# A change to a kernel

A Trainium2 kernel in Tile. Each change is traced through the code before it is run; then its result is given, and at the end why.

## The inputs

From the reference program:

~~~python
D_MODEL = 1024
BATCH = 1
SEQ = 256
DEPTH = 2
POOL_WINDOWS = (2, 4, 8, 16)
POOL_GROUP = D_MODEL // 8
POOL_WIDTH = POOL_GROUP * len(POOL_WINDOWS)
SSM_D_INNER = D_MODEL
SSM_HEAD_DIM = 64
SSM_HEADS = SSM_D_INNER // SSM_HEAD_DIM
SSM_GROUPS = 2
SSM_STATE = 128
SSM_CONV = 4
SSM_CHUNK = 128
SSM_CONV_DIM = SSM_D_INNER + 2 * SSM_GROUPS * SSM_STATE
EVEN_IN = POOL_WIDTH + SSM_D_INNER + SSM_CONV_DIM + SSM_HEADS
EVEN_MIX = POOL_WIDTH + SSM_D_INNER
FOX_HEADS = 8
FOX_HEAD_DIM = 64
FOX_WIDTH = FOX_HEADS * FOX_HEAD_DIM
MLA_HEADS = 8
MLA_NOPE = 64
MLA_ROPE = 32
MLA_V = 64
MLA_Q_RANK = 512
MLA_KV_RANK = 256
ROPE_THETA = 10000.0
ODD_IN = 3 * FOX_WIDTH + FOX_HEADS + MLA_Q_RANK + MLA_KV_RANK + MLA_ROPE
ODD_MIX = FOX_WIDTH + MLA_HEADS * MLA_V
ATTN_BLOCK = 128
D_FF = -(-8 * D_MODEL // (3 * 256)) * 256
DEEPNORM_ALPHA = (2 * DEPTH) ** 0.25
DEEPNORM_BETA = (8 * DEPTH) ** -0.25
N_EVEN = (DEPTH + 1) // 2
N_ODD = DEPTH // 2
LN_EPS = 1e-5
RMS_EPS = 1e-6
def setup_inputs(seed=0):
    out = dict(first_inputs(seed))
    for name, value in second_inputs(seed + 1).items():
        if name != "x":
            out[name + "_2"] = value
    return out
def setup_inputs(seed=0):
    import zlib
    import numpy as np
    out = dict(_drawn_inputs(seed))
    spreads = {}
    factors = {'pool_scale': 3.017,
     'conv_b': 8.0,
     'q_norm_w': 8.0,
     'kv_norm_w': 7.732,
     'norm_gains_2': 4.045}
    for name, (base, spread) in spreads.items():
        noise = np.random.default_rng([zlib.crc32(name.encode()), seed]).standard_normal(out[name].shape)
        drawn = base * np.exp(spread * noise) if base else spread * noise
        out[name] = jnp.asarray(drawn.astype(out[name].dtype))
    for name, factor in factors.items():
        out[name] = (out[name] * factor).astype(out[name].dtype)
    return out
~~~

## The kernel

This version passes the check below. Parts that the changes do not touch are left out, as marked.

~~~python
import heapq
import math
import numpy as np
import concourse.bass as bass
import concourse.tile as tile
from concourse import mybir
from concourse._compat import with_exitstack
F32 = mybir.dt.float32
F32R = mybir.dt.float32r
AF = mybir.ActivationFunctionType
OP = mybir.AluOpType
AX = mybir.AxisListType
PSUM = bass.MemoryType.PSUM
P = 128
D = 1024
ALPHA = 4 ** 0.25
LN_EPS = 1e-5
RMS_EPS = 1e-6
NEG = -1e30
FREE = ("pt", "pm")
WARM = 6
RAW_FIXED, RAW_BUFS, HL_BUFS = 3, 6, 10
RESERVE = 3000
ROWS, PG, PT, PO, HT = 4, 3, 3, 2, 4
PASSES = 1
HORIZON, URGENT, LAZY, LAZY_STEP = 40.0, 3.0, 45.0, 36.0
SIZE = {"F": 14840, "R": 30176, "S0": 2048, "S1": 2048, "T": 4096}
SLOTS = {
# ... lines 29 to 36 left out
DYN = {"F": (RAW_FIXED * 1024, SIZE["F"]), "R": (24576, SIZE["R"]), "T": (0, SIZE["T"])}
class Pair:
    def __init__(self, h, l):
        self.h, self.l = h, l
    def __getitem__(self, idx):
        return Pair(self.h[idx], self.l[idx])
class Tile:
    def __init__(self, space, shape, tag, bufs):
        self.space, self.shape, self.tag, self.bufs = space, list(shape), tag, bufs
        self.size = int(np.prod(shape[1:]))
        self.log, self.uses = [], 0
class View:
    def __init__(self, t, idx, p, steps=()):
        self.t, self.idx, self.p, self.steps = t, idx, p, steps
        self.shape = [p[1] - p[0]] + list(idx.shape)
    def __getitem__(self, key):
        key = key if isinstance(key, tuple) else (key,)
        a, b, _ = key[0].indices(self.shape[0])
        return View(self.t, self.idx[key[1:]], (self.p[0] + a, self.p[0] + b), self.steps + (("g", key),))
    def to_broadcast(self, shape):
        return View(self.t, np.broadcast_to(self.idx, shape[1:]), self.p, self.steps + (("b", shape),))
    def rearrange(self, pattern, **kw):
        lhs, rhs = (s.strip() for s in pattern.split("->"))
        if "(" in lhs:
            a, b = lhs[lhs.index("(") + 1:lhs.index(")")].split()
            n = self.idx.shape[0]
            shape = (kw[a], n // kw[a]) if a in kw else (n // kw[b], kw[b])
        else:
            shape = (-1,)
        return View(self.t, self.idx.reshape(shape), self.p, self.steps + (("r", pattern, kw),))
    def real(self, ap):
        for s in self.steps:
            if s[0] == "g":
                ap = ap[s[1]]
            elif s[0] == "b":
                ap = ap.to_broadcast(s[1])
            else:
                ap = ap.rearrange(s[1], **s[2])
        return ap
    def mask(self):
        if self.t.space == "P":
            return -1
        m = np.zeros(self.t.size, bool)
        m[self.idx.ravel()] = True
        return int.from_bytes(np.packbits(m).tobytes(), "big")
# ... lines 82 to 84 left out
class Program:
    TABLE = {AF.Exp: "exp", AF.Silu: "silu"}
    def __init__(self):
        self.ops, self.tags, self.lazy = [], {}, None
        for e in ("tensor", "vector", "scalar", "gpsimd", "sync"):
            setattr(self, e, Engine(self, e))
    def tile(self, shape, dtype, tag, bufs=1, space=None):
        t = Tile(space or ("R" if dtype == F32R else "F"), shape, tag, bufs)
        t.tag = tag or f"#{len(self.tags)}"
        self.tags.setdefault(t.tag, []).append(t)
        return View(t, np.arange(t.size).reshape(shape[1:]), (0, shape[0]))
# ... lines 96 to 154 left out
    def lag(self, a, b):
        if a.eng == b.eng:
            return 0.0 if a.eng == "tensor" else 0.13
        if b.eng == "tensor":
            return 0.27 if a.eng == "scalar" else 0.21
        return 0.2 if a.eng == "tensor" or b.eng == "gpsimd" else 0.14
# ... lines 161 to 177 left out
        t, at = 0.0, {}
# ... lines 179 to 194 left out
    def run(self):
# ... lines 196 to 205 left out
        for o in self.ops:
            o.wait = len(o.deps)
            if not o.wait:
                heapq.heappush(heaps[o.eng], (o.due, o.i))
        self.mem = {k: Arena(*v) for k, v in DYN.items()}
# ... lines 211 to 213 left out
        while len(done) < len(self.ops):
# ... lines 215 to 226 left out
            while again:
# ... lines 228 to 232 left out
                for e, heap in heaps.items():
# ... lines 234 to 272 left out
                    for s in o.succ:
                        s = self.ops[s]
                        s.ready = max(s.ready, o.end + self.lag(o, s))
                        s.wait -= 1
                        if not s.wait:
                            heapq.heappush(pending[s.eng], (s.ready, s.i))
                            heapq.heappush(events, s.ready)
# ... lines 280 to 288 left out
    def stuck(self, heaps):
        for e, h in heaps.items():
            for due, i in sorted(h)[:4]:
                o = self.ops[i]
                print(e, o.fn, i, round(due, 1), [(t.tag, t.size, t.at) for t in o.tiles])
        print({k: v.holes for k, v in self.mem.items()}, self.banks, self.live)
        raise RuntimeError("no order")
# ... lines 296 to 338 left out
    def release(self, t):
        self.live[t.tag] -= 1
        if t.space == "P":
            self.banks.append(t.at[1])
        elif t.at in self.busy:
            self.busy.discard(t.at)
        elif t.space != "D":
            self.mem[t.at[0]].free(t.at[1], t.size)
    def emit(self, ctx, tc):
        nc = tc.nc
        order = self.order()
        sb = ctx.enter_context(tc.tile_pool(name="sb", bufs=1))
        pp = ctx.enter_context(tc.tile_pool(name="ps", bufs=1, space=PSUM))
        dp = ctx.enter_context(tc.tile_pool(name="dr", bufs=1, space=bass.MemoryType.DRAM))
        base = {"F": sb.tile([P, SIZE["F"]], F32, name="f"), "R": sb.tile([P, SIZE["R"]], F32R, name="r")}
        bank = [pp.tile([P, 512], F32, name=f"bank{i}") for i in range(8)]
        dram, turn = {}, {}
        def real(v):
            if not isinstance(v, View):
                return v
            t = v.t
            space, at = t.at
            if space == "D":
                if t not in dram:
                    dram[t] = dp.tile(t.shape, F32, name=f"dram_{t.tag}")
                return v.real(dram[t])
            if space == "P":
                ap = bank[at][:, 0:t.size]
            else:
                if space not in ("F", "R") and turn.get(space) != t.space:
                    turn[space] = t.space
                    base[space] = sb.tile([P, SIZE[space]], F32 if t.space == "F" else F32R, tag=space,
                                          name=f"{space}_{t.space}")
                ap = base[space][:, at:at + t.size]
            if len(t.shape) > 2:
                names = "abcd"[:len(t.shape) - 1]
                ap = ap.rearrange(f"p ({' '.join(names)}) -> p {' '.join(names)}", **dict(zip(names, t.shape[1:])))
            return v.real(ap[:t.shape[0]])
        with tc.manual_schedule():
            for o in order:
                o.ins = getattr(getattr(nc, o.eng), o.fn)(*[real(v) for v in o.args], **{k: real(v) for k, v in o.kw.items()})
class Arena:
    def __init__(self, a, b):
        self.holes = [(a, b - a)]
    @staticmethod
    def up(n):
        return (n + 7) // 8 * 8
    def take(self, n):
        n = self.up(n)
        for a, s in reversed(self.holes) if n <= 64 else self.holes:
            if s >= n:
                i = self.holes.index((a, s))
                at = a + s - n if n <= 64 else a
                self.holes[i:i + 1] = [(a if n <= 64 else a + n, s - n)] if s > n else []
                return at
        return None
    def free(self, a, n):
        out = []
        for h in sorted(self.holes + [(a, self.up(n))]):
            if out and sum(out[-1]) == h[0]:
                out[-1] = (out[-1][0], out[-1][1] + h[1])
            else:
                out.append(h)
        self.holes = out
class Engine:
    def __init__(self, program, name):
        self._p, self._n = program, name
    def __getattr__(self, fn):
        def call(*args, **kw):
            self._p.record(self._n, fn, args, kw)
        return call
class Build:
    def __init__(self, prog, A):
        self.nc, self.A = prog, A
        nc = self.nc
        self.x = self.tile([P, 2, D], tag="x")
        for s in range(2):
            nc.sync.dma_start(self.x[:, s, :], A["x"][s * P:(s + 1) * P, :])
        warm = self.tile([P, P], tag="warm")
# ... lines 418 to 421 left out
        self.ident = self.tile([P, P], tag="ident")
        nc.gpsimd.memset(self.ident, 0.0)
        nc.gpsimd.affine_select(self.ident, self.ident, pattern=[[-1, P]], compare_op=OP.not_equal, fill=1.0,
                                base=0, channel_multiplier=1)
        self.upper = self.tile([P, P], tag="upper")
        nc.vector.memset(self.upper, 1.0)
        self.lower_r = self.tile([P, P], F32R, tag="lower_r")
        nc.gpsimd.affine_select(self.lower_r, self.upper, pattern=[[-1, P]], compare_op=OP.is_gt, fill=0.0,
                                base=0, channel_multiplier=1)
        nc.gpsimd.affine_select(self.upper, self.upper, pattern=[[1, P]], compare_op=OP.is_ge, fill=0.0,
                                base=0, channel_multiplier=-1)
        self.ones_r = self.tile([P, P], F32R, tag="ones_r")
        nc.vector.tensor_scalar(self.ones_r, self.ident, 0.0, 1.0, op0=OP.mult, op1=OP.add)
        self.mhalf = self.tile([P, 1], tag="mhalf")
        nc.vector.memset(self.mhalf, -0.5)
        self.cols = self.tile(list(A["cols"].shape), tag="cols")
        nc.sync.dma_start(self.cols, A["cols"])
        self.brow = self.tile([P, A["brow"].shape[1]], tag="brow")
        nc.sync.dma_start(self.brow, self.bcast(A["brow"], 0, A["brow"].shape[1]))
        self.mods = nc.tile([6, D], F32, "mods", 1, "D")
        self.sc = self.tile([P, 8], tag="sc")
    def tile(self, shape, dtype=F32, tag=None, bufs=1, space=None):
        return self.nc.tile(shape, dtype, tag, bufs, space)
    def bcast(self, src, off, n):
        return bass.AP(tensor=src.tensor, offset=src.offset + off, ap=[[0, P], [1, n]])
    def small(self, n):
        return self.tile([P, n])
    def row(self, i):
        t = self.tile([P, D], tag="row", bufs=ROWS)
        self.nc.sync.dma_start(t, self.bcast(self.A["rows"], i * D, D))
        return t
    def mm_bank(self):
        return self.tile([P, 512], tag="pm", bufs=4, space="P")
    def g_bank(self):
        return self.tile([P, 512], tag="pg", bufs=PG, space="P")
    def t_bank(self):
        return self.tile([P, 512], tag="pt", bufs=PT, space="P")
    def xt(self):
        return Pair(self.tile([P, 8, 256], F32R, tag="xth", bufs=2),
                    self.tile([P, 8, 256], F32R, tag="xtl", bufs=2))
    def split(self, dst, src):
        self.nc.scalar.copy(dst.h, src)
        self.nc.vector.tensor_sub(dst.l, src, dst.h)
    def unit(self, src, nk, n, scale=None):
        step = max(1, 1024 // n)
        out = []
        for k0 in range(0, nk, step):
            cnt = min(step, nk - k0)
            m = cnt * n
            raw = self.tile([P, 1024], F32, tag="raw", bufs=RAW_BUFS)
            self.nc.sync.dma_start(raw[:, :m], src[:, k0 * n:k0 * n + m])
            w = Pair(self.tile([P, 1024], F32R, tag="wh", bufs=HL_BUFS),
                     self.tile([P, 1024], F32R, tag="wl", bufs=HL_BUFS))
            if scale is None:
                self.split(w[:, :m], raw[:, :m])
            else:
                for k in range(cnt):
                    sl, c = slice(k * n, (k + 1) * n), scale[:, k0 + k:k0 + k + 1]
                    self.nc.scalar.activation(w.h[:, sl], raw[:, sl], AF.Copy, scale=c)
                    self.nc.vector.scalar_tensor_tensor(w.l[:, sl], raw[:, sl], c, w.h[:, sl],
                                                        op0=OP.mult, op1=OP.subtract)
            out += [w[:, k * n:(k + 1) * n] for k in range(cnt)]
        return out
    def units(self, src, i0, cnt, nk, n):
        return [w for u in range(cnt) for w in self.unit(src[i0 + u], nk, n)]
    def mm3(self, ps, s, m, first, last):
        t = self.nc.tensor
        t.matmul(ps, s.h, m.h, start=first, stop=False)
        t.matmul(ps, s.h, m.l, start=False, stop=False)
        t.matmul(ps, s.l, m.h, start=False, stop=last)
    def act_lin(self, ps, X, half, kbs, W, k_of=None, first=True, last=True):
        for i, kb in enumerate(kbs):
            self.mm3(ps, X[:, kb, half * P:(half + 1) * P], W[kb if k_of is None else k_of + i],
                     first and i == 0, last and i == len(kbs) - 1)
    def wt_lin(self, ps, X, kbs, W, c0):
        for i, kb in enumerate(kbs):
            self.mm3(ps, W[i][:, c0:c0 + P], X[:, kb, :], i == 0, i == len(kbs) - 1)
    def to_T(self, X, half, src, kb0, bank=None):
        nb = src.shape[-1] // P
        ps = (bank or self.t_bank)()
        for j in range(nb):
            self.nc.tensor.transpose(ps[:, j * P:(j + 1) * P], src[:, j * P:(j + 1) * P], self.ident)
        v = ps[:, :nb * P].rearrange("p (a b) -> p a b", a=nb)
        return self.split(X[:, kb0:kb0 + nb, half * P:(half + 1) * P], v)
    def rstd(self, src, mult, eps):
        n = src.shape[-1]
        r = self.small(n)
        g = self.nc.gpsimd
        if mult == 1.0:
            g.tensor_scalar(r, src, eps, 0.0, op0=OP.add, op1=OP.add)
        else:
            g.tensor_scalar(r, src, mult, eps, op0=OP.mult, op1=OP.add)
        o = self.small(n)
        g.tensor_tensor(o, r, self.mhalf.to_broadcast([P, n]) if n > 1 else self.mhalf, op=OP.pow)
        return o
    def rstd2(self, ss, eps=RMS_EPS):
        g = self.nc.gpsimd
        a, b, o = self.small(1), self.small(1), self.small(1)
        g.tensor_scalar(a, ss[:, 0:1], D * eps, 0.0, op0=OP.add, op1=OP.add)
        g.tensor_scalar(b, ss[:, 1:2], a, 1.0 / D, op0=OP.add, op1=OP.mult)
        g.tensor_tensor(o, b, self.mhalf, op=OP.pow)
        return o
    def layer_norm(self, half, acc, grow, brow, X):
        nc = self.nc
        x = self.x[:, half, :]
        st = self.tile([P, 2, 6], F32, tag="st", bufs=2)
# ... lines 528 to 542 left out
    def finish(self, acc, parts, ln, want=True):
        grow, brow = self.row(ln), self.row(ln + 1)
        X = self.xt() if want else None
        parts(0)
        self.layer_norm(0, acc[0], grow, brow, X)
        parts(1)
        self.rest = lambda: self.layer_norm(1, acc[1], grow, brow, X)
        return X
    def log1p_exp_neg_abs(self, v, n):
        nc = self.nc
        a = self.small(n)
        nc.vector.scalar_tensor_tensor(a, v, -1.0, v, op0=OP.mult, op1=OP.max)
        e = self.small(n)
        nc.scalar.activation(e, a, AF.Exp, scale=-1.0)
        q = self.small(n)
        nc.vector.tensor_scalar(q, e, 2.0, None, op0=OP.add)
        nc.vector.reciprocal(q, q)
        s = self.small(n)
        nc.vector.tensor_mul(s, e, q)
        s2 = self.small(n)
        nc.vector.tensor_mul(s2, s, s)
        p = self.small(n)
        nc.vector.tensor_scalar(p, s2, 1.0 / 17, None, op0=OP.mult)
        for k in (15, 13, 11, 9, 7, 5, 3):
            nc.vector.scalar_tensor_tensor(p, p, 1.0 / k, s2, op0=OP.add, op1=OP.mult)
        nc.vector.scalar_tensor_tensor(p, p, 1.0, s, op0=OP.add, op1=OP.mult)
        return p
    def heads(self, ap, d):
        return ap.rearrange("p (h d) -> p h d", d=d)
    def even_mixer(self):
        nc, A = self.nc, self.A
        X = self.xt()
        for half in range(2):
            for c in range(2):
                self.to_T(X, half, self.x[:, half, c * 512:(c + 1) * 512], c * 4, self.mm_bank)
        kbs = range(8)
# ... lines 579 to 584 left out
        def t2k(n, dt=F32):
            return self.tile([P, 512], dt, tag=n, bufs=2)
        def c4(shape, dt=F32):
            return self.tile(shape, dt)
        def conv_pair(ps, blk, dst):
            acc = t2k("acc").rearrange("p (a b) -> p a b", a=2)
            for j in range(2):
                a, p = acc[:, j, :], ps[:, j * 256:(j + 1) * 256]
                nc.scalar.activation(a, p, AF.Identity, scale=cw[:, blk + j, 3:4], bias=cb[:, blk + j:blk + j + 1])
                for s in (1, 2, 3):
                    nc.vector.scalar_tensor_tensor(a[:, s:], p[:, :256 - s], cw[:, blk + j, 3 - s:4 - s], a[:, s:],
                                                   op0=OP.mult, op1=OP.add)
            nc.scalar.activation(dst.rearrange("p a b -> p (a b)"), acc.rearrange("p a b -> p (a b)"), AF.Silu)
        conv = []
        for ch in (2, 0, 1):
            W = self.units(A["e_in"], ch * 2, 2, 4, 512)
# ... lines 601 to 607 left out
            if ch == 2:
                dw = t2k("dw")[:, 0:128]
                nc.sync.dma_start(dw, A["e_dt"])
                dwr = self.tile([P, 8, 32], F32R, tag="dwr")
                dwv = dw.rearrange("p (k n) -> p k n", n=16)
                ea = self.tile([P, 16], F32, tag="ea")
# ... lines 614 to 626 left out
                dt = self.tile([P, 32], F32, tag="dt")
                nc.vector.tensor_scalar(dt, v, 0.0, None, op0=OP.max)
                nc.vector.scalar_tensor_tensor(dt, lp, 2.0, dt, op0=OP.mult, op1=OP.add)
                da = self.tile([P, 32], F32, tag="da")
# ... lines 631 to 633 left out
                dar = Pair(self.tile([P, 32], F32R, tag="dah"), self.tile([P, 32], F32R, tag="dal"))
# ... lines 635 to 640 left out
                ex = self.tile([P, 32], F32, tag="ex")
                nc.scalar.activation(ex, pe[:, 0:32], AF.Exp)
                lm = {}
                for c in range(2):
                    L = self.tile([P, 4, 4, P], F32, tag=("lm0", "lm1")[c])
                    for q in range(4):
                        sg = self.tile([P, 512], tag="pseg", bufs=2, space="P")
                        rr = self.tile([P, 2, 512], F32R, tag="segr", bufs=1)
# ... lines 649 to 659 left out
        tb = self.t_bank()
        bn = self.tile([P, 2, P], F32, tag="bn")
# ... lines 662 to 665 left out
        cbm = self.tile([P, 4, P], F32, tag="cbm")
# ... lines 667 to 676 left out
        xd = [self.tile([P, D], tag=f"xd{c}") for c in range(2)]
        xdt = [self.tile([P, D], tag=f"xdt{c}") for c in range(2)]
# ... lines 679 to 696 left out
        W = self.units(A["e_in"], 6, 2, 4, 512)
# ... lines 698 to 700 left out
        PAD = 16
        for b in (0, 2):
# ... lines 703 to 705 left out
            for j in range(2):
                g = b + j
                u = self.tile([P, PAD + 256], F32, tag="u", bufs=1)
# ... lines 709 to 711 left out
                for i in range(g + 1):
                    w = 1 << i
                    t = self.tile([P, PAD + 256], F32, tag="us", bufs=2)
# ... lines 715 to 717 left out
                df = self.tile([P, 256], F32, tag="df", bufs=1)
# ... lines 719 to 729 left out
        for c in range(2):
            W = self.units(A["e_in"], 8 + 2 * c, 2, 4, 512)
            for half in range(2):
                self.act_lin(zb[half][c], X, half, kbs, W)
        for half in range(2):
# ... lines 735 to 744 left out
        Y = self.xt()
# ... lines 746 to 778 left out
        W = [self.unit(A["e_out"][2 + i], 4, 512, nw[:, i // 2 * 4:i // 2 * 4 + 4]) for i in range(4)]
        def parts(half):
            for c in range(2):
                self.act_lin(acc[half][c], Y, half, range(8), W[c] + W[2 + c], first=False)
        return self.finish(acc, parts, 0)
    def ffn(self, l, X, ln, last=False):
        nc, A = self.nc, self.A
        G, U, Dn = A["gate"][l], A["up"][l], A["down"][l]
        kbs = range(8)
        def ht():
            return Pair(self.tile([P, 4, 256], F32R, tag="hth", bufs=HT),
                        self.tile([P, 4, 256], F32R, tag="htl", bufs=HT))
        def gu0():
            H = ht()
            Wg, Wu = self.units(G, 0, 2, 4, 512), self.units(U, 0, 2, 4, 512)
            for half in range(2):
# ... lines 795 to 799 left out
                s = self.tile([P, 512], F32, tag="sg", bufs=2)
# ... lines 801 to 804 left out
        def gu(j):
            H = ht()
# ... lines 807 to 810 left out
            for b in range(nb):
# ... lines 812 to 814 left out
                s = self.tile([P, 512], F32, tag="sg", bufs=2)[:, 0:256]
# ... lines 816 to 819 left out
        def dw(j):
            return [w for u in range(2 if j < 5 else 1) for w in self.unit(Dn[2 * j + u], 2, D)]
        def down(j, H, W, half, c):
            nb = 4 if j < 5 else 2
            self.act_lin(acc[half][c], H, half, range(nb), [w[:, c * 512:(c + 1) * 512] for w in W],
                         first=j == 0, last=j == 4)
# ... lines 826 to 828 left out
        def downs(half, *js):
            for j in js:
                if j not in Ws:
                    Ws[j] = dw(j)
                for c in range(2):
                    down(j, Hs[j], Ws[j], half, c)
# ... lines 835 to 847 left out
        def parts(half):
            downs(half, *((5, 4)[1 - half:]))
        return self.finish(acc, parts, ln, want=not last)
    def odd_mixer(self, X):
        nc, A = self.nc, self.A
        kbs = range(8)
        fgb = self.brow[:, 48:56]
        qnw, kvnw = self.cols[:, 72:76], self.cols[:, 76:78]
        cs = self.tile([P, 2, 2, 16], F32, tag="cs")
        nc.sync.dma_start(cs, A["rope"])
        Wk, Wv = self.units(A["o_ckv"], 0, 2, 4, 296), self.units(A["o_in"], 0, 2, 4, 512)
        fl = self.tile([P, 16], F32, tag="fl")
        kr = self.tile([P, 2, 32], F32, tag="kr")
        ckn = self.tile([P, 2, 256], F32, tag="ckn")
        def big(n, shape=(P, 4, 256)):
            return self.tile(list(shape), F32, tag="qk", bufs=5)
        vf = big("vf", (P, 2, 512))
        def rope(dst, src, half, nh):
            b = self.heads
            n = nh * 32
            co, si = cs[:, half, 0, None, :].to_broadcast([P, 2 * nh, 16]), \
                cs[:, half, 1, None, :].to_broadcast([P, 2 * nh, 16])
            t1 = self.tile([P, 256], F32, tag="rp1", bufs=1)[:, :n]
            t2 = self.tile([P, 256], F32, tag="rp2", bufs=1)[:, :n]
            nc.vector.tensor_tensor(b(t1, 16), b(src, 16), co, op=OP.mult)
            nc.vector.tensor_tensor(b(t2, 16), b(src, 16), si, op=OP.mult)
            t1, t2, d = b(t1, 32), b(t2, 32), b(dst, 32)
            nc.vector.tensor_sub(d[:, :, 0:16], t1[:, :, 0:16], t2[:, :, 16:32])
            nc.vector.tensor_add(d[:, :, 16:32], t1[:, :, 16:32], t2[:, :, 0:16])
        def rms_scale(dst, src, n):
            ss = self.small(1)
            nc.scalar.activation(dst, src, AF.Square, accum_out=ss)
            r = self.rstd(ss, 1.0 / n, RMS_EPS)
            nc.scalar.activation(dst, src, AF.Copy, scale=r)
        for half in range(2):
            pk, pv = self.mm_bank(), self.mm_bank()
            if half:
                self.rest()
            self.act_lin(pk[:, :296], X, half, kbs, Wk)
            self.act_lin(pv, X, half, kbs, Wv)
            nc.vector.tensor_add(fl[:, half * 8:half * 8 + 8], pk[:, 288:296], fgb)
            rope(kr[:, half, :], pk[:, 256:288], half, 1)
            rms_scale(ckn[:, half, :], pk[:, 0:256], 256)
            nc.scalar.copy(vf[:, half, :], pv)
        lp = self.log1p_exp_neg_abs(fl, 16)
        lf = self.tile([P, 16], F32, tag="lf")
        nc.vector.tensor_scalar(lf, fl, 0.0, None, op0=OP.min)
        nc.vector.scalar_tensor_tensor(lf, lp, -2.0, lf, op0=OP.mult, op1=OP.add)
        uo = self.tile([P, 2, P], F32, tag="uo")
        nc.gpsimd.tensor_copy(uo[:, 0, :], self.upper)
        nc.gpsimd.memset(uo[:, 1, :], 1.0)
        pf = self.t_bank()
        nc.tensor.matmul(pf[:, 0:16], self.upper, lf, start=True, stop=False)
        nc.tensor.matmul(pf[:, 8:16], uo[:, 1, :], lf[:, 0:8], start=False, stop=True)
        fq = self.tile([P, 16], F32, tag="fq")
        nc.scalar.copy(fq, pf[:, 0:16])
        pk = self.t_bank()[0:8, 0:256]
        nc.tensor.matmul(pk, lf[:, 0:8], uo.rearrange("p a b -> p (a b)"), start=True, stop=False)
        nc.tensor.matmul(pk[:, 128:256], lf[:, 8:16], self.upper, start=False, stop=True)
        fk = Pair(self.tile([8, 256], F32R, tag="fkh"), self.tile([8, 256], F32R, tag="fkl"))
        self.split(fk, pk)
        pick = self.tile([8, 8], F32R, tag="pick")
        nc.vector.tensor_copy(pick, self.ident[0:8, 0:8])
        def decay(h):
            dm = self.tile([P, 384], F32, tag="dm", bufs=4)
            pb = self.tile([P, 512], tag="pb", space="P")
            one = pick[:, h:h + 1].to_broadcast([8, P])
            nc.tensor.matmul(pb[:, 0:256], one, fk.h, start=True, stop=False)
            nc.tensor.matmul(pb[:, 0:256], one, fk.l, start=False, stop=True)
            nc.scalar.activation(dm[:, 0:128], pb[:, 0:128], AF.Identity, scale=-1.0, bias=fq[:, h:h + 1])
            nc.scalar.activation(dm[:, 128:384], pb[:, 0:256], AF.Identity, scale=-1.0, bias=fq[:, 8 + h:9 + h])
            for o in (0, 256):
                nc.gpsimd.affine_select(dm[:, o:o + 128], dm[:, o:o + 128], pattern=[[-1, P]],
                                        compare_op=OP.is_ge, fill=NEG, base=0, channel_multiplier=1)
            return dm
        dz = self.tile([P, 384], F32, tag="dz")
        nc.gpsimd.memset(dz, 0.0)
        for o in (0, 256):
            nc.gpsimd.affine_select(dz[:, o:o + 128], dz[:, o:o + 128], pattern=[[-1, P]], compare_op=OP.is_ge,
                                    fill=NEG, base=0, channel_multiplier=1)
        def proj_T(dst, XX, kk, W, c0, bank):
            for b in (0, 2):
                ps = bank()
                for j in range(2):
                    self.wt_lin(ps[:, j * 256:(j + 1) * 256], XX, kk, W, c0 + (b + j) * P)
                nc.scalar.copy(dst[:, b:b + 2, :].rearrange("p a b -> p (a b)"), ps)
        qf, kf = big("qf"), big("kf")
        proj_T(qf, X, kbs, self.units(A["o_in"], 2, 2, 4, 512), 0, self.g_bank)
        proj_T(kf, X, kbs, self.units(A["o_in"], 4, 2, 4, 512), 0, self.g_bank)
        O = self.xt()
        dms = [decay(h) for h in range(4)]
        def fox_mask(h):
            if len(dms) < 8 and h:
                dms.append(decay(len(dms)))
            return dms[h]
        def norm_T(dst, src, nb):
            for b in range(0, nb, 2):
                tb = self.t_bank()
                for j in range(2):
                    for half in range(2):
                        nc.tensor.transpose(tb[:, j * 256 + half * P:j * 256 + (half + 1) * P],
                                            src[:, half, (b + j) * P:(b + j + 1) * P], self.ident)
                self.split(dst[:, b:b + 2, :], tb.rearrange("p (a b) -> p a b", a=2))
        def attend(pair, qT, kT, v, dmask, scale, qr=None, krT=None):
            po = self.tile([P, 512], tag="po", bufs=PO, space="P")
            for i in range(2):
                h = pair * 2 + i
                pr = slice(i * 64, i * 64 + 64)
                S = self.g_bank()
                q, k = qT[pr, pair, :], kT[pr, pair, :]
                for (o, n, qs) in ((0, 128, 0), (128, 256, 128)):
                    nc.tensor.matmul(S[:, o:o + n], q[:, qs:qs + P], k[:, 0:n], start=True, stop=qr is None)
                    if qr is not None:
                        rr = slice((h % 4) * 32, (h % 4) * 32 + 32)
                        nc.tensor.matmul(S[:, o:o + n], qr[rr, h // 4, qs:qs + P], krT[rr, 0:n],
                                         start=False, stop=True, tile_position=((h % 4) * 32, 0))
                m = self.tile([P, 384], F32, tag="sm", bufs=3)
                nc.vector.scalar_tensor_tensor(m, S[:, 0:384], scale, dmask(h), op0=OP.mult, op1=OP.add)
                mx = self.small(2)
                sums = self.small(2)
                for a, (o, n) in enumerate(((0, 128), (128, 256))):
                    nc.vector.tensor_reduce(mx[:, a:a + 1], m[:, o:o + n], axis=AX.X, op=OP.max, negate=True)
                    nc.scalar.activation(m[:, o:o + n], m[:, o:o + n], AF.Exp, bias=mx[:, a:a + 1],
                                         accum_out=sums[:, a:a + 1])
                nc.vector.reciprocal(sums, sums)
                for a, (o, n) in enumerate(((0, 128), (128, 256))):
                    nc.vector.tensor_scalar(m[:, o:o + n], m[:, o:o + n], sums[:, a:a + 1], None, op0=OP.mult)
                tb = self.t_bank()
                for a in range(3):
                    nc.tensor.transpose(tb[:, a * P:(a + 1) * P], m[:, a * P:(a + 1) * P], self.ident)
                pT = self.tile([P, 384], F32, tag="pT", bufs=2)
                nc.scalar.copy(pT, tb[:, 0:384])
                vs = slice(h * 64, h * 64 + 64)
                nc.tensor.matmul(po[pr, 0:256], v[:, 0, vs], pT[:, 0:256], start=True, stop=False)
                nc.tensor.matmul(po[pr, 128:256], v[:, 1, vs], pT[:, 256:384], start=False, stop=True)
            return po[:, 0:256]
        for p in range(4):
            po = attend(p, qf, kf, vf, fox_mask, 0.125)
            self.split(O[:, p, :], po)
        W = self.units(A["o_in"], 6, 2, 4, 512)
        cqn = self.tile([P, 2, 512], tag="cqn")
        for half in range(2):
            pq = self.mm_bank()
            self.act_lin(pq, X, half, kbs, W)
            rms_scale(cqn[:, half, :], pq, 512)
        LT = self.xt()
        norm_T(LT[:, 4:6, :], ckn, 2)
        norm_T(LT[:, 0:4, :], cqn, 4)
        Wkv = self.unit(A["o_ukv"], 2, D, kvnw)
        kn, vm = big("kn"), big("vm", (P, 2, 512))
        proj_T(kn, LT[:, 4:6, :], range(2), Wkv, 0, self.mm_bank)
        for half in range(2):
            pv = self.mm_bank()
            self.act_lin(pv, LT[:, 4:6, :], half, range(2), [w[:, 512:] for w in Wkv])
            nc.scalar.copy(vm[:, half, :], pv)
        Wq, Wr = self.unit(A["o_uqn"], 4, 512, qnw), self.unit(A["o_uqr"], 4, 256, qnw)
        qn = big("qn")
        proj_T(qn, LT, range(4), Wq, 0, self.mm_bank)
        qro = self.tile([P, 2, 256], F32, tag="qro")
        for half in range(2):
            pq = self.mm_bank()
            self.act_lin(pq[:, 0:256], LT, half, range(4), Wr)
            rope(qro[:, half, :], pq[:, 0:256], half, 8)
        qrT = self.tile([P, 2, 256], F32, tag="qrT")
        krT = self.tile([P, 256], F32, tag="krT")
        tb = self.t_bank()
        for b in range(2):
            for half in range(2):
                nc.tensor.transpose(tb[:, b * 256 + half * P:b * 256 + (half + 1) * P],
                                    qro[:, half, b * P:(b + 1) * P], self.ident)
        nc.scalar.copy(qrT.rearrange("p a b -> p (a b)"), tb)
        krr = self.tile([P, 2, 4, 32], F32, tag="krr")
        nc.gpsimd.tensor_copy(krr, kr[:, :, None, :].to_broadcast([P, 2, 4, 32]))
        tb = self.t_bank()
        for half in range(2):
            nc.tensor.transpose(tb[:, half * P:(half + 1) * P], krr[:, half].rearrange("p a b -> p (a b)"), self.ident)
        nc.scalar.copy(krT, tb[:, 0:256])
        acc = [[self.mm_bank() for c in range(2)], None]
        W0 = [self.unit(A["o_out"][c], 4, 512) for c in range(2)]
        for c in range(2):
            self.act_lin(acc[0][c], O, 0, range(4), W0[c], last=False)
        for p in range(4):
            po = attend(p, qn, kn, vm, lambda h: dz, 96 ** -0.5, qrT, krT)
            self.split(O[:, 4 + p, :], po)
        W1 = [self.unit(A["o_out"][2 + c], 4, 512) for c in range(2)]
        acc[1] = [self.mm_bank() for c in range(2)]
        def parts(half):
            for c in range(2):
                if half:
                    self.act_lin(acc[half][c], O, half, range(8), W0[c] + W1[c])
                else:
                    self.act_lin(acc[half][c], O, half, range(4, 8), W1[c], k_of=0, first=False)
        return self.finish(acc, parts, 4)
    def at(self, tag, bufs, dt=F32, n=512):
        return self.tile([P, n], dt, tag=tag, bufs=bufs)
    def modulation(self):
        nc, A = self.nc, self.A
        nc.scalar.activation(self.sc, self.cols[:, 80:88], AF.Silu)
        s4 = self.small(4)
        nc.vector.tensor_reduce(s4, self.ident.rearrange("p (a b) -> p a b", a=4), axis=AX.X, op=OP.add)
        sel = self.tile([P, P], F32R, tag="sel")
        nc.vector.tensor_copy(sel.rearrange("p (a b) -> p a b", a=32), s4[:, None, :].to_broadcast([P, 32, 4]))
        for g, kind in enumerate(("shift", "scale", "gate")):
# ... lines 1051 to 1058 left out
            ps = self.tile([P, 512], tag="pada", space="P")
# ... lines 1060 to 1091 left out
    def mod(self, i):
        t = self.tile([P, D], tag="row", bufs=ROWS)
        self.nc.sync.dma_start(t, self.mods[i:i + 1, :].to_broadcast([P, D]))
        return t
    def premod(self, half, G, M, X):
        nc = self.nc
        x = self.x[:, half, :]
        a = self.tile([P, D], tag="pre", bufs=2)
# ... lines 1100 to 1109 left out
    def post(self, half, acc, G, out=None):
        nc = self.nc
        x = self.x[:, half, :]
        a = self.tile([P, D], tag="pre", bufs=2)
# ... lines 1114 to 1124 left out
    def short_conv(self):
        nc, A = self.nc, self.A
        kbs = range(8)
        cw = self.cols[:, 160:184].rearrange("p (b j) -> p b j", j=3)
        X = self.xt()
        M0, G0 = self.mod(0), self.mod(1)
        W = [self.units(A["sc_in"], 2 * c, 2, 4, 512) for c in range(2)]
        bT = [self.tile([P, 4, 256], tag=f"bT{c}") for c in range(2)]
        for half in range(2):
# ... lines 1134 to 1136 left out
            for c in range(2):
                pb = self.mm_bank()
                self.act_lin(pb, X, half, kbs, W[c])
                s = self.tile([P, 512], F32, tag="bn", bufs=2)
# ... lines 1141 to 1146 left out
        Y = self.xt()
        for ch in range(2):
            Wc, Wv = self.units(A["sc_in"], 4 + 2 * ch, 2, 4, 512), self.units(A["sc_in"], 8 + 2 * ch, 2, 4, 512)
            for b in range(4):
# ... lines 1151 to 1154 left out
                t = self.tile([P, 258], F32, tag="cv", bufs=2)
# ... lines 1156 to 1159 left out
                o = self.tile([P, 256], F32, tag="cvo", bufs=2)
# ... lines 1161 to 1166 left out
        W = [self.unit(A["sc_out"][i], 4, 512) for i in range(4)]
        X = self.xt()
        G1, M3, G2 = self.mod(2), self.mod(3), self.mod(4)
        for half in range(2):
# ... lines 1171 to 1175 left out
        def rest():
            self.post(1, acc[1], G1)
            self.premod(1, G2, M3, X)
        self.rest = rest
        return X
    def mlp(self, X, out):
        nc, A = self.nc, self.A
        kbs = range(8)
        NJ = 8
        def ht():
            return Pair(self.tile([P, 4, 256], F32R, tag="hth", bufs=HT),
                        self.tile([P, 4, 256], F32R, tag="htl", bufs=HT))
        def relu2(s, ps):
            nc.scalar.activation(s, ps, AF.Relu)
            nc.vector.scalar_tensor_tensor(s, ps, 0.0, s, op0=OP.max, op1=OP.mult)
        H0 = [ht(), ht()]
        W = [self.units(A["mlp_in"], 2 * c, 2, 4, 512) for c in range(2)]
        for half in range(2):
            if half:
                self.rest()
            for c in range(2):
                ps = self.mm_bank()
                self.act_lin(ps, X, half, kbs, W[c])
                s = self.tile([P, 512], F32, tag="sg", bufs=2)
# ... lines 1200 to 1202 left out
        def up(j):
            H = ht()
            W = self.units(A["mlp_in"], 2 * j, 2, 4, 512)
            for b in (0, 2):
                ps = self.g_bank()
                for i in range(2):
                    self.wt_lin(ps[:, i * 256:(i + 1) * 256], X, kbs, W, (b + i) * P)
                s = self.tile([P, 512], F32, tag="sg", bufs=2)
                relu2(s, ps)
                self.split(H[:, b:b + 2, :], s.rearrange("p (a b) -> p a b", a=2))
            return H
        acc = [[self.mm_bank() for c in range(2)] for h in range(2)]
        def down(j, H, W, half, c):
            self.act_lin(acc[half][c], H, half, range(4), [w[:, c * 512:(c + 1) * 512] for w in W],
                         first=j == 0, last=j == NJ - 1)
        Hs = {0: H0[0], 1: H0[1]}
        for j in range(NJ):
            W = [w for u in range(2) for w in self.unit(A["mlp_out"][2 * j + u], 2, D)]
# ... lines 1221 to 1228 left out
        for half in range(2):
# ... lines 1230 to 1232 left out
STAGES = ("even", "ffn0", "odd", "ffn1", "block2")
@with_exitstack
def body(ctx, tc, A, out, stages=STAGES):
    prog = Program()
    B = Build(prog, A)
    B.rest = lambda: None
    X = None
    def need():
        T = B.xt()
        for half in range(2):
            for c in range(2):
                B.to_T(T, half, B.x[:, half, c * 512:(c + 1) * 512], c * 4)
        B.rest = lambda: None
        return T
    if "even" in stages:
        X = B.even_mixer()
    B.modulation()
    if "ffn0" in stages:
        X = B.ffn(0, X or need(), 2)
    if "odd" in stages:
        X = B.odd_mixer(X or need())
    if "ffn1" in stages:
        X = B.ffn(1, X or need(), 6, last=True)
    if "block2" in stages:
        B.mlp(B.short_conv(), out)
    else:
        B.rest()
        for s in range(2):
            prog.sync.dma_start(out[s * P:(s + 1) * P, :], B.x[:, s, :])
    prog.emit(ctx, tc)
    return prog
def host_inputs(inp):
    g = {k: np.ascontiguousarray(np.asarray(v)) for k, v in inp.items()
         if not k.startswith(("hg_", "s5_", "na_", "ctx_", "c_ctx"))}
    def cols(w, c0, c1, k):
        n = c1 - c0
        K = w.shape[0]
        return np.ascontiguousarray(
            w[:, c0:c1].reshape(K // (P * k), k, P, n).transpose(0, 2, 1, 3).reshape(-1, P, k * n))
    def chunks(w, order):
        return np.concatenate([cols(w, a, b, 4) for a, b in order])
    def c512(a, b):
        return [(i, i + 512) for i in range(a, b, 512)]
    def kmajor(w, k):
        return np.concatenate([cols(w[i:i + k * P], c, c + 512, k) for i in range(0, w.shape[0], k * P)
                               for c in range(0, w.shape[1], 512)])
    def colform(v):
        return np.ascontiguousarray(v.reshape(-1, P).T)
# ... lines 1281 to 1297 left out
    def ffn(w):
        return np.stack([np.concatenate([chunks(w[l], c512(0, 2560)), cols(w[l], 2560, 2816, 8)]) for l in range(2)])
# ... lines 1300 to 1327 left out
def kernel(**inputs):
    import concourse.bacc as _bacc
    from concourse.bass_utils import run_bass_kernel_spmd as _run
    nc = _bacc.Bacc("TRN2", target_bir_lowering=False, num_devices=1)
    arrays = host_inputs(inputs)
    A = {n: nc.dram_tensor(n, a.shape, mybir.dt.from_np(a.dtype), kind="ExternalInput").ap()
         for n, a in arrays.items()}
    out = nc.dram_tensor("out", (256, D), F32, kind="ExternalOutput").ap()
    with tile.TileContext(nc) as tc:
        body(tc, A, out)
    r = _run(nc, [arrays], core_ids=[0])
    return r.results[0]["out"].reshape(1, 256, D)
~~~

## The check

Each version is built for the chip and then run in the instruction-level simulator with its race detector on. The run must end, and the outputs must be finite and agree with the reference within bounds. A version can fail by a data race, a semaphore race, a deadlock, NaN or inf, wrong values, a read of memory that it has not written, or a refusal by the build. The simulator fills memory that was never written with NaN and refuses most reads of bytes that still belong to an earlier tile. Tile gives a tile its slot at its first write; tiles of one tag take their slots in the order in which the code first writes them, while other ready work may be reordered; a deadlock over slots is found when the kernel is built.

## Change 1, to the kernel above

~~~diff
--- before.py
+++ after.py
@@ -23,6 +23,7 @@
 RESERVE = 3000
 ROWS, PG, PT, PO, HT = 4, 3, 3, 2, 4
 PASSES = 1
+QK, PT_ACT = 9, (0,)
 HORIZON, URGENT, LAZY, LAZY_STEP = 40.0, 3.0, 45.0, 36.0
 SIZE = {"F": 14840, "R": 30176, "S0": 2048, "S1": 2048, "T": 4096}
 SLOTS = {
@@ -859,9 +860,11 @@
         fl = self.tile([P, 16], F32, tag="fl")
         kr = self.tile([P, 2, 32], F32, tag="kr")
         ckn = self.tile([P, 2, 256], F32, tag="ckn")
-        def big(n, shape=(P, 4, 256)):
-            return self.tile(list(shape), F32, tag="qk", bufs=5)
-        vf = big("vf", (P, 2, 512))
+        def values():
+            return self.tile([P, 2, 512], F32, tag="qk", bufs=QK)
+        def four():
+            return self.tile([P, 2, 2, 256], F32, tag="qk", bufs=QK)
+        vf = values()
         def rope(dst, src, half, nh):
             b = self.heads
             n = nh * 32
@@ -890,56 +893,50 @@
             rms_scale(ckn[:, half, :], pk[:, 0:256], 256)
             nc.scalar.copy(vf[:, half, :], pv)
         lp = self.log1p_exp_neg_abs(fl, 16)
-        lf = self.tile([P, 16], F32, tag="lf")
-        nc.vector.tensor_scalar(lf, fl, 0.0, None, op0=OP.min)
-        nc.vector.scalar_tensor_tensor(lf, lp, -2.0, lf, op0=OP.mult, op1=OP.add)
+        lfz = self.tile([P, 2, 24], F32, tag="lfz")
+        nc.gpsimd.memset(lfz, 0.0)
+        nc.vector.tensor_scalar(fl, fl, 0.0, None, op0=OP.min)
+        nc.vector.scalar_tensor_tensor(lfz[:, :, 8:16], lp.rearrange("p (a b) -> p a b", a=2), -2.0,
+                                       fl.rearrange("p (a b) -> p a b", a=2), op0=OP.mult, op1=OP.add)
         uo = self.tile([P, 2, P], F32, tag="uo")
         nc.gpsimd.tensor_copy(uo[:, 0, :], self.upper)
         nc.gpsimd.memset(uo[:, 1, :], 1.0)
-        pf = self.t_bank()
-        nc.tensor.matmul(pf[:, 0:16], self.upper, lf, start=True, stop=False)
-        nc.tensor.matmul(pf[:, 8:16], uo[:, 1, :], lf[:, 0:8], start=False, stop=True)
-        fq = self.tile([P, 16], F32, tag="fq")
-        nc.scalar.copy(fq, pf[:, 0:16])
-        pk = self.t_bank()[0:8, 0:256]
-        nc.tensor.matmul(pk, lf[:, 0:8], uo.rearrange("p a b -> p (a b)"), start=True, stop=False)
-        nc.tensor.matmul(pk[:, 128:256], lf[:, 8:16], self.upper, start=False, stop=True)
-        fk = Pair(self.tile([8, 256], F32R, tag="fkh"), self.tile([8, 256], F32R, tag="fkl"))
-        self.split(fk, pk)
-        pick = self.tile([8, 8], F32R, tag="pick")
-        nc.vector.tensor_copy(pick, self.ident[0:8, 0:8])
-        def decay(h):
-            dm = self.tile([P, 384], F32, tag="dm", bufs=4)
-            pb = self.tile([P, 512], tag="pb", space="P")
-            one = pick[:, h:h + 1].to_broadcast([8, P])
-            nc.tensor.matmul(pb[:, 0:256], one, fk.h, start=True, stop=False)
-            nc.tensor.matmul(pb[:, 0:256], one, fk.l, start=False, stop=True)
-            nc.scalar.activation(dm[:, 0:128], pb[:, 0:128], AF.Identity, scale=-1.0, bias=fq[:, h:h + 1])
-            nc.scalar.activation(dm[:, 128:384], pb[:, 0:256], AF.Identity, scale=-1.0, bias=fq[:, 8 + h:9 + h])
-            for o in (0, 256):
-                nc.gpsimd.affine_select(dm[:, o:o + 128], dm[:, o:o + 128], pattern=[[-1, P]],
-                                        compare_op=OP.is_ge, fill=NEG, base=0, channel_multiplier=1)
-            return dm
+        pf = self.t_bank()[0:16]
+        for i, c in ((0, 8), (1, 0)):
+            sl = slice(i * 256, i * 256 + 256)
+            nc.tensor.matmul(pf[:, sl], lfz[:, 0, c:c + 16], uo.rearrange("p a b -> p (a b)"), start=True, stop=False)
+            nc.tensor.matmul(pf[:, i * 256 + P:i * 256 + 256], lfz[:, 1, c:c + 16], self.upper, start=False, stop=True)
+        e16 = self.tile([16, 2, 8], F32, tag="e16")
+        for i in range(2):
+            nc.vector.tensor_copy(e16[:, i, :], self.ident[0:16, 0:16].rearrange("p (a b) -> p a b", b=2)[:, :, i])
+        def decay(k, q, t):
+            for i, dst in enumerate((k, q)):
+                e = e16[:, :, 4 * (1 - i) + 2 * t:4 * (1 - i) + 2 * t + 2]
+                nc.vector.scalar_tensor_tensor(dst[64:80], pf[:, None, None, i * 256:i * 256 + 256].to_broadcast([16, 2, 2, 256]),
+                                               (-8.0, 8.0)[i], e[:, :, :, None].to_broadcast([16, 2, 2, 256]),
+                                               op0=OP.mult, op1=OP.add)
         dz = self.tile([P, 384], F32, tag="dz")
         nc.gpsimd.memset(dz, 0.0)
         for o in (0, 256):
             nc.gpsimd.affine_select(dz[:, o:o + 128], dz[:, o:o + 128], pattern=[[-1, P]], compare_op=OP.is_ge,
                                     fill=NEG, base=0, channel_multiplier=1)
-        def proj_T(dst, XX, kk, W, c0, bank):
-            for b in (0, 2):
+        def proj_T(dst, XX, kk, W, bank):
+            for t in range(2):
                 ps = bank()
                 for j in range(2):
-                    self.wt_lin(ps[:, j * 256:(j + 1) * 256], XX, kk, W, c0 + (b + j) * P)
-                nc.scalar.copy(dst[:, b:b + 2, :].rearrange("p a b -> p (a b)"), ps)
-        qf, kf = big("qf"), big("kf")
-        proj_T(qf, X, kbs, self.units(A["o_in"], 2, 2, 4, 512), 0, self.g_bank)
-        proj_T(kf, X, kbs, self.units(A["o_in"], 4, 2, 4, 512), 0, self.g_bank)
+                    self.wt_lin(ps[:, j * 256:(j + 1) * 256], XX, kk, W, (2 * t + j) * P)
+                for i in range(2):
+                    v = ps[i * 64:i * 64 + 64].rearrange("p (a b) -> p a b", a=2)
+                    if i in PT_ACT:
+                        nc.scalar.copy(dst[t][0:64, i], v)
+                    else:
+                        nc.vector.tensor_copy(dst[t][0:64, i], v)
+        kf, qf = [four(), four()], [four(), four()]
+        proj_T(qf, X, kbs, self.units(A["o_in"], 2, 2, 4, 512), self.g_bank)
+        proj_T(kf, X, kbs, self.units(A["o_in"], 4, 2, 4, 512), self.g_bank)
         O = self.xt()
-        dms = [decay(h) for h in range(4)]
-        def fox_mask(h):
-            if len(dms) < 8 and h:
-                dms.append(decay(len(dms)))
-            return dms[h]
+        for t in range(2):
+            decay(kf[t], qf[t], t)
         def norm_T(dst, src, nb):
             for b in range(0, nb, 2):
                 tb = self.t_bank()
@@ -948,21 +945,17 @@
                         nc.tensor.transpose(tb[:, j * 256 + half * P:j * 256 + (half + 1) * P],
                                             src[:, half, (b + j) * P:(b + j + 1) * P], self.ident)
                 self.split(dst[:, b:b + 2, :], tb.rearrange("p (a b) -> p a b", a=2))
-        def attend(pair, qT, kT, v, dmask, scale, qr=None, krT=None):
+        def attend(pair, qT, kT, v, rows, scale):
             po = self.tile([P, 512], tag="po", bufs=PO, space="P")
             for i in range(2):
                 h = pair * 2 + i
                 pr = slice(i * 64, i * 64 + 64)
                 S = self.g_bank()
-                q, k = qT[pr, pair, :], kT[pr, pair, :]
+                q, k = (x[pair // 2][0:rows, i, pair % 2, :] for x in (qT, kT))
                 for (o, n, qs) in ((0, 128, 0), (128, 256, 128)):
-                    nc.tensor.matmul(S[:, o:o + n], q[:, qs:qs + P], k[:, 0:n], start=True, stop=qr is None)
-                    if qr is not None:
-                        rr = slice((h % 4) * 32, (h % 4) * 32 + 32)
-                        nc.tensor.matmul(S[:, o:o + n], qr[rr, h // 4, qs:qs + P], krT[rr, 0:n],
-                                         start=False, stop=True, tile_position=((h % 4) * 32, 0))
+                    nc.tensor.matmul(S[:, o:o + n], q[:, qs:qs + P], k[:, 0:n], start=True, stop=True)
                 m = self.tile([P, 384], F32, tag="sm", bufs=3)
-                nc.vector.scalar_tensor_tensor(m, S[:, 0:384], scale, dmask(h), op0=OP.mult, op1=OP.add)
+                nc.vector.scalar_tensor_tensor(m, S[:, 0:384], scale, dz, op0=OP.mult, op1=OP.add)
                 mx = self.small(2)
                 sums = self.small(2)
                 for a, (o, n) in enumerate(((0, 128), (128, 256))):
@@ -982,7 +975,7 @@
                 nc.tensor.matmul(po[pr, 128:256], v[:, 1, vs], pT[:, 256:384], start=False, stop=True)
             return po[:, 0:256]
         for p in range(4):
-            po = attend(p, qf, kf, vf, fox_mask, 0.125)
+            po = attend(p, qf, kf, vf, 80, 0.125)
             self.split(O[:, p, :], po)
         W = self.units(A["o_in"], 6, 2, 4, 512)
         cqn = self.tile([P, 2, 512], tag="cqn")
@@ -994,40 +987,38 @@
         norm_T(LT[:, 4:6, :], ckn, 2)
         norm_T(LT[:, 0:4, :], cqn, 4)
         Wkv = self.unit(A["o_ukv"], 2, D, kvnw)
-        kn, vm = big("kn"), big("vm", (P, 2, 512))
-        proj_T(kn, LT[:, 4:6, :], range(2), Wkv, 0, self.mm_bank)
+        kn, vm = [four(), four()], values()
+        proj_T(kn, LT[:, 4:6, :], range(2), Wkv, self.mm_bank)
         for half in range(2):
             pv = self.mm_bank()
             self.act_lin(pv, LT[:, 4:6, :], half, range(2), [w[:, 512:] for w in Wkv])
             nc.scalar.copy(vm[:, half, :], pv)
         Wq, Wr = self.unit(A["o_uqn"], 4, 512, qnw), self.unit(A["o_uqr"], 4, 256, qnw)
-        qn = big("qn")
-        proj_T(qn, LT, range(4), Wq, 0, self.mm_bank)
+        qn = [four(), four()]
+        proj_T(qn, LT, range(4), Wq, self.mm_bank)
         qro = self.tile([P, 2, 256], F32, tag="qro")
         for half in range(2):
             pq = self.mm_bank()
             self.act_lin(pq[:, 0:256], LT, half, range(4), Wr)
             rope(qro[:, half, :], pq[:, 0:256], half, 8)
-        qrT = self.tile([P, 2, 256], F32, tag="qrT")
-        krT = self.tile([P, 256], F32, tag="krT")
         tb = self.t_bank()
-        for b in range(2):
+        for t in range(2):
             for half in range(2):
-                nc.tensor.transpose(tb[:, b * 256 + half * P:b * 256 + (half + 1) * P],
-                                    qro[:, half, b * P:(b + 1) * P], self.ident)
-        nc.scalar.copy(qrT.rearrange("p a b -> p (a b)"), tb)
-        krr = self.tile([P, 2, 4, 32], F32, tag="krr")
-        nc.gpsimd.tensor_copy(krr, kr[:, :, None, :].to_broadcast([P, 2, 4, 32]))
-        tb = self.t_bank()
+                nc.tensor.transpose(tb[:, t * 256 + half * P:t * 256 + (half + 1) * P],
+                                    qro[:, half, t * P:(t + 1) * P], self.ident)
+        for h in range(8):
+            nc.scalar.copy(qn[h // 4][64:96, h % 2, h % 4 // 2], tb[h % 4 * 32:h % 4 * 32 + 32, h // 4 * 256:h // 4 * 256 + 256])
+        tb = self.t_bank()[0:32]
         for half in range(2):
-            nc.tensor.transpose(tb[:, half * P:(half + 1) * P], krr[:, half].rearrange("p a b -> p (a b)"), self.ident)
-        nc.scalar.copy(krT, tb[:, 0:256])
+            nc.tensor.transpose(tb[:, half * P:(half + 1) * P], kr[:, half, :], self.ident)
+        for t in range(2):
+            nc.scalar.copy(kn[t][64:96], tb[:, None, None, 0:256].to_broadcast([32, 2, 2, 256]))
         acc = [[self.mm_bank() for c in range(2)], None]
         W0 = [self.unit(A["o_out"][c], 4, 512) for c in range(2)]
         for c in range(2):
             self.act_lin(acc[0][c], O, 0, range(4), W0[c], last=False)
         for p in range(4):
-            po = attend(p, qn, kn, vm, lambda h: dz, 96 ** -0.5, qrT, krT)
+            po = attend(p, qn, kn, vm, 96, 96 ** -0.5)
             self.split(O[:, 4 + p, :], po)
         W1 = [self.unit(A["o_out"][2 + c], 4, 512) for c in range(2)]
         acc[1] = [self.mm_bank() for c in range(2)]
~~~

### Trace

1. Hunks in order.
 - New constants `QK, PT_ACT = 9, (0,)`.
 - `big` (tag `qk`, bufs 5) becomes `values()` [P,2,512] and `four()` [P,2,2,256], both 1024 words, tag `qk`, bufs 9.
 - `lf`, `fq`, `fk`, `pick`, `dm` and bank `pb` go. `lfz` [P,2,24], `e16` [16,2,8] and one `pt` bank `pf[0:16]` come in, and `decay` now writes partitions 64:80 of k and q.
 - `proj_T` splits each bank by partition half, with ACT for i=0 and DVE for i=1.
 - `attend` uses one matmul per block over `rows` partitions and masks with `dz`.
 - The MLA part writes rope rows into 64:96 of `qn` and `kn`; `qrT`, `krT` and `krr` go.

2. Does `lfz` hold the same log-forget values? `log1p_exp_neg_abs(fl, 16)` is recorded before `nc.vector.tensor_scalar(fl, fl, 0.0, None, op0=OP.min)`, so it sees the raw `fl`. Then `lfz[:, :, 8:16]` = -2·lp + min(fl,0), the old formula. Both inputs are viewed (2,8), matching `fl[:, half * 8:half * 8 + 8]`. Columns 0:8 and 16:24 come from the gpsimd memset, which covers the whole tile and is recorded earlier; the overlapping write is a tracked dependency. All 48 words are written.

3. `pf` by hand.
 - i=0, c=8: the stationary operand is `lfz[:,0,8:24]`, so rows 0..7 are lf and rows 8..15 are zero. The moving operand `uo` is upper then ones. Columns 0:128 get half 0's cumulative sum, and columns 128:256 get half 0's total. The second matmul adds half 1's cumulative sum at 128:256. Rows 0..7 are F_h and rows 8..15 are 0.
 - i=1, c=0: slice 0:16 puts lf in rows 8..15 and zeros in rows 0..7, into columns 256:512.

4. Two groups share one bank and quadrant: does the second `start=True` harm the first? The Trainium skill's PSUM page says the first matmul of a group clears written bits over the 2 KiB bank, not data. Group 0 has had both its matmuls by then, and TensorE matmuls run in program order. Each group's second matmul finds its own columns' bits set and adds. If the private scheduler swapped the groups' matmuls, the sum would break, but all four write the same bank on one engine; whether `record` orders disjoint columns is in left-out lines. The older `S` bank had open groups at disjoint columns too: (0,128), then (128,256). Each was start/add back to back on the same columns, so a similar demand was already placed on the recorder. That leaves a small residue, not a fault.

5. Do the one-hots select the right head? `e16[p,i,a]` is 1 where p = 2a+i.
 - For k (i=0 in `decay`), a runs over 4+2t and 5+2t, so p = 8+4t+2b+i.
 - For q, a = 2t+b, so p = 4t+2b+i.
 - With h = 4t+2b+i, k has -8F in rows 0..7 and the one-hot at 8+h; q has the one-hot at h and 8F in rows 8..15.
 - The product is 8F_h(query) - 8F_h(key). Times 0.125 this is F(query) - F(key), equal to the old `fq` bias minus the broadcast `fk`.
 - First head: t=0, b=0, i=0 gives k 8, q 0. Middle head h=5: t=1, b=0, i=1 gives k 13, q 5. Last head h=7: t=1, b=1, i=1 gives k 15, q 7. All agree.

6. View mechanics. `pf[:, None, None, a:b]` gives index shape (1,1,256), broadcast to (2,2,256). `e[:, :, :, None]` gives (2,2,1), likewise broadcast. `ident[0:16,0:16]` with b=2 reshapes to (8,2), and `[:, :, i]` gives 8, matching `e16[:, i, :]`. Shapes agree.

7. Is the `decay` instruction legal? One input is PSUM at partition 0, the other SBUF at partition 0, and the output is SBUF at 64. That is a single PSUM tensor input, as the PSUM page requires, and fp32 throughout. The pattern of `e` has steps 8,1,0 over 2,2,256, three free dims that do not merge. The skill names a three-pattern 3-D layout for the vector engine, but does not say which layout `scalar_tensor_tensor` with an immediate takes. This stays open as the main build doubt.

8. `proj_T`: t=0, j=1 computes weights columns 128:256, which is pair 1; partitions 64:128 are its odd head. It is stored in `dst[0][0:64, 1, 1]`. `attend` for pair 1, i=1 reads `x[0][0:80, 1, 1, :]`. For pair 3, i=0 it reads `x[1][.,0,1]`, which t=1, j=1, i=0 wrote. ACT and DVE read the same bank in different quadrants (0-63 against 64-127), so no collision follows even if they overlap. Writing PSUM 64:128 to SBUF 0:64 moves partitions through dim 0 on both sides.

9. Are all 80 rows written? 0:64 come from `proj_T`, four [64,2,256] writes per tensor. 64:80 come from `dst[64:80]` for both k and q, both t, before the attend loop. Rows 80:128 are never written and `0:rows` never reads them. `values()` tiles are written in full by half 0 and half 1.

10. MLA rows. The transpose of `qro[:, half, t*128:...]` puts head 4t+r at partitions 32r. The copy for h=6 reads partitions 64:96, columns 256:512, into `qn[1][64:96, 0, 1]`. `attend` pair 3, i=0 reads `[1][0:96,0,1]`. For h=3 it reads 96:128, columns 0:256, into `qn[0][64:96,1,1]`, which is pair 1, i=1. `kr[:, half, :]` is [128,32], so its transpose is [32,128] and fits `tb[0:32]`. It is broadcast into all four heads of both `kn` tiles. Scale `96 ** -0.5` multiplies both terms, as when they accumulated in one bank. Correct.

11. Mask: old `dm` filled NEG above the diagonal at offsets 0 and 256. `dz` does this with zeros elsewhere, and decay now arrives through S. Precision: F may reach the hundreds, times 8 a few thousand; fp32 rounding there, divided by 8, is about 1e-5 to 1e-4 in a logit. The one-hot products are exact. This is harmless.

12. Slots of `qk` in creation order: vf, kf0, kf1, qf0, qf1, kn0, kn1, vm, qn0, qn1. The tenth waits for one release. vf, kf and qf are last read by the fox loop, which needs no `qn`, so there is no cycle by count. `kf` is created before `qf` but written later; both are within nine.

13. Space: Fox needs five live tiles against three before (+2048 words), while four `dm` buffers (1536 words) are gone. MLA gains 2048 and loses 1024. The base tiles keep their sizes, so the SBUF total is unchanged. Whether early `kn`/`vm` tiles could starve `sm` or `pT` in the arena depends on `place` and `order`, which are left out. A failure there would be the "no order" error.

14. PSUM: `pf` now stays live across both projections until `decay`. The projections need only `pg` banks, and the second `pf`-era bank and `pb` vanish. With `pt` capped at 3 and 8 banks in all, no printed demand closes a loop.

15. Weighing: values, indices, row coverage and PSUM groups agree. The riskiest new access is the K=80 read of partitions 64:80, closed by `scalar_tensor_tensor(dst[64:80], ...)`, called for both t before the attend loop. What remains is the three-dim operand of step 7 and the unseen allocator. The forecast is that this version passes.

Verdict before the run: it passes the check (chance of passing: 77 in 100).

### Result

The version was refused by the build.

~~~text
AssertionError: scalar_tensor_tensor: in0 lowers to [[512, 16], [0, 2], [0, 2], [1, 256]], which has 3 free dimensions of more than one element; the compiler back end takes at most two besides the partition dimension (contiguous dimensions merge: slice or rearrange the operand so that they do, or issue one scalar_tensor_tensor per outer index) (the compiler back end: "ScalarTensorTensor instruction requires 2D or 3D inputs")
  line 1328, in kernel: body(tc, A, out)
  line 1253, in body: prog.emit(ctx, tc)
  line 380, in emit: o.ins = getattr(getattr(nc, o.eng), o.fn)(*[real(v) for v in o.args], **{k: real(v) for k, v in o.kw.items()})
~~~

## Trying a fix

Step 7 left this limit open, naming `e`. The message names in0 first: `pf` broadcast to [16, 2, 2, 256] gives [0, 2], [0, 2], [1, 256], three dimensions against two. One instruction per head parity, dropping that index, shortens both operands.

~~~diff
--- before.py
+++ after.py
@@ -913,7 +913,8 @@
             for i, dst in enumerate((k, q)):
                 e = e16[:, :, 4 * (1 - i) + 2 * t:4 * (1 - i) + 2 * t + 2]
-                nc.vector.scalar_tensor_tensor(dst[64:80], pf[:, None, None, i * 256:i * 256 + 256].to_broadcast([16, 2, 2, 256]),
-                                               (-8.0, 8.0)[i], e[:, :, :, None].to_broadcast([16, 2, 2, 256]),
-                                               op0=OP.mult, op1=OP.add)
+                for j in range(2):
+                    nc.vector.scalar_tensor_tensor(dst[64:80, j], pf[:, None, i * 256:i * 256 + 256].to_broadcast([16, 2, 256]),
+                                                   (-8.0, 8.0)[i], e[:, j, :, None].to_broadcast([16, 2, 256]),
+                                                   op0=OP.mult, op1=OP.add)
         dz = self.tile([P, 384], F32, tag="dz")
         nc.gpsimd.memset(dz, 0.0)
@@ -1013,5 +1014,6 @@
             nc.tensor.transpose(tb[:, half * P:(half + 1) * P], kr[:, half, :], self.ident)
         for t in range(2):
-            nc.scalar.copy(kn[t][64:96], tb[:, None, None, 0:256].to_broadcast([32, 2, 2, 256]))
+            for i in range(2):
+                nc.scalar.copy(kn[t][64:96, i], tb[:, None, 0:256].to_broadcast([32, 2, 256]))
         acc = [[self.mm_bank() for c in range(2)], None]
         W0 = [self.unit(A["o_out"][c], 4, 512) for c in range(2)]
~~~

Each `decay` input now has two free dimensions, steps 0,1 for `pf` and 1,0 for `e`, and the four writes per tile pair cover the same rows. The like broadcast into `kn` is split as a precaution. No tile is added. Six more instructions may shift the private scheduler's order, and a fault later in emission may have been hidden; the arithmetic and row coverage otherwise agree. Chance of passing: 80 in 100.

The patched version passed the check.

The run confirms that the build accepts the operands once `decay` works one head parity at a time, and that values and order hold in the check (the patched version was not run on a chip). It cures the refusal and keeps the change, giving up the single write per tensor. "The message names in0 first": it names in0 alone. The split of the copy into `kn` was not tested alone, so its need is not proven.

## Why change 1 failed

The deciding rule comes from the build's message: a `scalar_tensor_tensor` operand may keep at most two free dimensions of more than one element, after contiguous ones merge. Before the change the masks came from `dmask(h)` as plain two-dimensional tiles and decay was formed by `activation`, so no printed call of this instruction took an operand broadcast over several axes.

On a chip. The build refuses this version, so no program exists and nothing reaches a chip.

The trace in hindsight. Step 7 reached the line, counted three free dimensions for `e` that do not merge, and left that open as "the main build doubt" while the forecast went to a pass. It never wrote out the steps and counts of the broadcast `pf`, whose two zero-step dimensions also stand apart. The printed code gave a hint: the kernel's other `scalar_tensor_tensor` calls whose operands are printed in full keep to two free dimensions or fewer, so these two operands were the outliers.

Step 6 checked that the shapes agree in the view class, which says nothing of the lowered pattern. Step 4 said that the older `S` bank had open groups; each group there closed before the next began. The patched version keeps the `pf` matmuls of step 4 unchanged and passes, so the order in doubt there did no harm.

To carry over. When a change gives `scalar_tensor_tensor` operands broadcast or sliced over several axes, write each operand as step and count pairs, merge contiguous dimensions, and count the free dimensions of more than one element that do not merge: the build takes at most two. A matching logical shape does not settle this.
